# A change to a kernel

A Trainium2 kernel in Tile. Each change is traced through the code before it is run; then its result is given, and at the end why.

## The inputs

From the reference program:

~~~python
D_MODEL = 1024
BATCH = 1
SEQ = 256
DEPTH = 2
N_A_LAYERS = DEPTH // 2
N_B_LAYERS = DEPTH - N_A_LAYERS
CONV_WIDTH = 3
FFN_HIDDEN = -(-8 * D_MODEL // (3 * 256)) * 256
N_HEADS = 16
N_KV_GROUPS = 4
HEADS_PER_GROUP = N_HEADS // N_KV_GROUPS
HEAD_DIM = 64
L_CMP = 32
D_CMP = 16
L_SLC = 64
N_SEL = 16
WINDOW = 512
CMP_HIDDEN = 256
Q_BLOCK = 64
N_KV_SETS = 6
RMS_EPS = 1e-5
NEG_INF = -1e30
FORCE_BONUS = 1e4
DEPTH_2 = 1
ATTN_WIDTH = D_MODEL // 2
ATTN_HEAD_DIM = 64
N_ATTN_HEADS = ATTN_WIDTH // ATTN_HEAD_DIM
MLSTM_WIDTH = D_MODEL - ATTN_WIDTH
N_MLSTM_HEADS = 4
MLSTM_HEAD_DIM = MLSTM_WIDTH // N_MLSTM_HEADS
MLSTM_CHUNK = 64
CONV_WIDTH_2 = 4
DILATED_PATTERNS = ((128, 1), (512, 4), (2048, 16))
ATTN_BLOCK = 128
ATTN_SCALE = ATTN_HEAD_DIM ** -0.5
D_FF = ((8 * D_MODEL // 3 + 255) // 256) * 256
N_MOD = 6
RMS_EPS_2 = 1e-6
IN_COLS = sum(IN_SPLITS)
_drawn_inputs = setup_inputs
def setup_inputs(seed=0):
    out = dict(first_inputs(seed))
    for name, value in second_inputs(seed + 1).items():
        if name != "x":
            out[name + "_2"] = value
    return out
def setup_inputs(seed=0):
    import zlib
    import numpy as np
    out = dict(_drawn_inputs(seed))
    spreads = {}
    factors = {'kv_norm': 7.14,
     'cmp_pe_k': 8.0,
     'cmp_pe_v': 8.0,
     'b_norm': 8.0,
     'f_norm': 2.959,
     'g_mix_2': 4.337,
     'b_conv_2': 64.0,
     'b_igate_2': 200.0,
     'q_norm_g_2': 8.0,
     'k_norm_g_2': 8.0,
     'mlstm_norm_g_2': 19.65,
     'g_ffn_2': 4.078}
    for name, (base, spread) in spreads.items():
        noise = np.random.default_rng([zlib.crc32(name.encode()), seed]).standard_normal(out[name].shape)
        drawn = base * np.exp(spread * noise) if base else spread * noise
        out[name] = __import__('jax').numpy.asarray(drawn.astype(out[name].dtype))
    for name, factor in factors.items():
        out[name] = (out[name] * factor).astype(out[name].dtype)
    return out
~~~

## The kernel

This version passes the check below. Parts that the changes do not touch are left out, as marked.

~~~python
import math
from contextlib import ExitStack
import numpy as np
import concourse.bass as bass
import concourse.tile as tile
from concourse import mybir
from concourse._compat import with_exitstack
F32 = mybir.dt.float32
F32R = mybir.dt.float32r
AF = mybir.ActivationFunctionType
OP = mybir.AluOpType
AX = mybir.AxisListType
T, D, F = 256, 1024, 2816
# ... lines 14 to 16 left out
def _pieces():
    p = [("a_in", c, h) for c in (2, 4, 3, 5, 0, 1) for h in range(2)]
    p += [("a_out", c, h) for c in range(2) for h in range(2)]
    for j in range(NJ):
# ... lines 21 to 37 stand in the diff
         ("k_g", 1), ("cT", 8), ("pe_k", 16), ("pe_v", 16), ("b_if", 8)]
COL = {}
_o = 0
for _n, _w in _COLS:
    COL[_n] = slice(_o, _o + _w)
    _o += _w
NCOL = _o
# ... lines 45 to 52 left out
def _tables():
    t = np.zeros((128, NTAB), np.float32)
    q = np.arange(128)[:, None]
    k = np.arange(256)[None, :]
    t[:, TAB["ident"]] = np.eye(128)
    t[:, TAB["ones"]] = 1.0
    dist = q + 128 - k
    t[:, TAB["R"]] = np.where(dist >= 0, -dist, NEG)
    c = ((dist >= 0) & (dist <= 128)) * 1.0 + ((dist >= 0) & (dist % 4 == 0)) + ((dist >= 0) & (dist % 16 == 0))
    t[:, TAB["lnc"]] = np.where(c > 0, np.log(np.maximum(c, 1.0)), NEG)
    t[:, TAB["mask"]] = np.where(k >= q, 0.0, NEG)
    t[:, TAB["triu"]] = (k >= q) * 1.0
    rc = np.full((128, 2, 16), NEG)
    n = np.arange(15)[None, :]
    for b in range(2):
        tt = q + 128 * b
        rc[:, b, :15] = np.where(16 * n + 31 <= tt, 16 * n + 15.5 - tt, NEG)
    t[:, TAB["Rc"]] = rc.reshape(128, 32)
    t[:, TAB["slope"]] = np.array([SLOPES[h] for h in Q_ORDER])[None, :]
    for cc in range(8):
        for s in range(2):
# ... lines 74 to 80 stand in the diff
        nc = self.nc
        e = ctx.enter_context
        self.cn = e(tc.tile_pool(name="cn", bufs=1))
        self.wp = e(tc.tile_pool(name="wp", bufs=1))
        self.ac = e(tc.tile_pool(name="ac", bufs=1))
        self.ps = e(tc.tile_pool(name="ps", bufs=1, space=bass.MemoryType.PSUM))
        self.cfg = cfg
        self.cache, self.rawc = {}, {}
        self.x = [self.cn.tile([128, D], F32, name=f"x{b}") for b in range(2)]
        self.ident = self.cn.tile([128, 128], F32, name="ident")
        nc.scalar.dma_start(self.ident, tabs[:, :128])
        self.cols = self.cn.tile([128, NCOL], F32, name="cols")
        nc.scalar.dma_start(self.cols, cols)
        for b in range(2):
            for h in range(2):
                nc.sync.dma_start(self.x[b][:, h * 512:(h + 1) * 512],
                                  x[b * 128:(b + 1) * 128, h * 512:(h + 1) * 512])
            if b == 0:
# ... lines 99 to 106 stand in the diff
        s = TAB[n]
        return self.tabs[:, s.start - 128:s.stop - 128]
    def col(self, n, i=None, m=1):
        s = COL[n]
        return self.cols[:, s] if i is None else self.cols[:, s.start + i:s.start + i + m]
    def s4(self, name, shape=None, dt=F32):
        return self.ac.tile([128, 1056] if shape is None else shape, dt, name=name, tag="s4", bufs=self.cfg["s4"])
    def s2(self, name, shape=None, dt=F32):
        return self.ac.tile([128, 512] if shape is None else shape, dt, name=name, tag="s2", bufs=self.cfg["s2"])
    def s1(self, name, shape=None, dt=F32):
        return self.ac.tile([128, 256] if shape is None else shape, dt, name=name, tag="s1", bufs=self.cfg["s1"])
    def sm(self, name, w, bufs=4):
        return self.ac.tile([128, w], F32, name=name, tag=f"sm_{name}", bufs=bufs)
    def xt(self, name):
        return self.ac.tile([128, 8, 128], F32R, name=name, tag="xt", bufs=self.cfg["xt"])
    def pm(self, shape=None):
        return self.ps.tile(shape or [128, 512], F32, name="pm", tag="pm", bufs=self.cfg["mm"])
    def pa(self, shape=None):
        return self.ps.tile(shape or [128, 512], F32, name="pa", tag="pa", bufs=self.cfg["acc"])
    def pt(self, shape=None):
        return self.ps.tile(shape or [128, 4, 128], F32, name="pt", tag="pt", bufs=self.cfg["tp"])
# ... lines 128 to 134 stand in the diff
        return self.rawc[key]
    def split(self, hi, lo, src):
        self.nc.scalar.copy(hi, src)
        self.nc.vector.tensor_sub(lo, src, hi.bitcast(F32))
# ... lines 139 to 147 stand in the diff
    def mm3(self, ps, xh, xl, wh, wl, start, stop):
        mm = self.nc.tensor.matmul
        mm(ps, xh, wh, start=start, stop=False)
        mm(ps, xh, wl, start=False, stop=False)
# ... lines 152 to 163 stand in the diff
    def rstd_of(self, parts, eps):
        nc = self.nc
        t = self.sm("ms", 1)
        nc.vector.tensor_scalar(t, parts[:, 0:1], parts[:, 1:2], eps, op0=OP.add, op1=OP.add)
        r = self.sm("rstd", 1, bufs=8)
# ... lines 169 to 179 left out
    def xT_half(self, b, h, dst, gain=None, src=None, affine=None):
        nc = self.nc
        src = self.x[b] if src is None else src
        p = self.pt()
        for i in range(4):
            k = h * 4 + i
            nc.tensor.transpose(p[:, i, :], src[:, k * 128:(k + 1) * 128], self.ident)
        t = self.s2("xg", [128, 4, 128])
        if affine is None:
            nc.vector.tensor_mul(t, p, gain[:, h * 4:h * 4 + 4].unsqueeze(2).to_broadcast([128, 4, 128]))
# ... lines 190 to 197 stand in the diff
        for h in range(2):
            self.xT_half(b, h, dst, gain, src, affine)
        return dst
    def norm(self, gain, eps, post=None):
        X, R, parts = {}, {}, {}
        def after(b, h, bank):
# ... lines 204 to 209 left out
            self.xT_half(b, h, X[b], gain)
            self.squares(b, parts[b], h)
            if h == 1:
                r = self.rstd_of(parts[b], eps)
                R[b] = post(r) if post else r
# ... lines 215 to 221 stand in the diff
            hs = slice(h * 512, (h + 1) * 512)
            xs = self.x[b][:, hs]
            if gate is None:
                nc.vector.tensor_add(xs, xs, bank)
            else:
                t = self.s2("gy")
                nc.vector.tensor_mul(t, bank, gate[:, hs])
                nc.vector.tensor_add(xs, xs, t)
            self.squares(b, parts[b][:, :2], h)
            if fin is not None:
                nc.vector.tensor_mul(xs, xs, fin[:, hs])
                self.squares(b, parts[b][:, 2:], h)
            if h == 0:
                return
            r = self.rstd_of(parts[b], eps)
            rr = r
            if fin is not None:
                t, u = self.sm("ms", 1), self.sm("ms", 1)
                nc.vector.tensor_add(t, parts[b][:, 2:3], parts[b][:, 3:4])
                nc.vector.tensor_scalar(t, t, r, r, op0=OP.mult, op1=OP.mult)
                nc.vector.tensor_scalar(t, t, 1.0e-6, None, op0=OP.add)
                nc.gpsimd.tensor_tensor(u, t, self.mhalf[:, 0:1], op=OP.pow)
                rr = self.sm("rstd", 1, bufs=8)
                nc.vector.tensor_mul(rr, r, u)
            xn = self.s4("xn", [128, D])
            X[b] = self.xt("xh"), self.xt("xl")
            for k in range(2):
                ks = slice(k * 512, (k + 1) * 512)
# ... lines 250 to 257 stand in the diff
        hts = {}
        def gu(b, j):
            p = self.pm()
            self.proj(p, x[b], f"gu{layer}", j)
            t = self.s1("th")
            nc.scalar.activation(t, p[:, :256], AF.Tanh, scale=0.5 if rs is None else rs[b][0])
            sg = self.s1("sg")
            nc.vector.scalar_tensor_tensor(sg, t, 1.0, p[:, :256], op0=OP.add, op1=OP.mult)
            h = self.s1("hh")
            nc.vector.scalar_tensor_tensor(h, sg, 0.5 if rs is None else rs[b][1], p[:, 256:], op0=OP.mult,
                                           op1=OP.mult)
            q = self.pt([128, 2, 128])
            for i in range(2):
                nc.tensor.transpose(q[:, i, :], h[:, i * 128:(i + 1) * 128], self.ident)
            hh, hl = self.s1("hth", [128, 2, 128], F32R), self.s1("htl", [128, 2, 128], F32R)
            self.split(hh, hl, q)
            hts[b, j] = (hh, hl)
        def dn(b, j):
            hh, hl = hts.pop((b, j))
            last = j == NJ - 1
            for n, i in ((0, 0), (0, 1), (1, 0), (1, 1)) if last else ((0, 0), (1, 0), (0, 1), (1, 1)):
                hi, lo = self.w((f"dn{layer}", j, 0), i)
                self.mm3(acc[b][n], hh[:, i, :], hl[:, i, :], hi[:, n * 512:(n + 1) * 512],
                         lo[:, n * 512:(n + 1) * 512], j == 0 and i == 0, last and i == 1)
                if last and i == 1:
                    after(b, n, acc[b][n])
        for j in range(NJ):
# ... lines 285 to 293 stand in the diff
                between(j)
        dn(1, NJ - 1)
    def rs_of(self, r):
        a = self.sm("rsa", 1)
        b = self.sm("rsb", 1)
# ... lines 299 to 307 left out
        first, X, RS = self.norm(self.col("a_norm"), 1e-5, post)
# ... lines 309 to 316 left out
        Y = [(self.xt("yh"), self.xt("yl")) for b in range(2)]
# ... lines 318 to 355 left out
    def outproj(self, Y, name, after):
        for c in range(2):
            for b in range(2):
                p = self.pa()
                self.proj(p, Y[b], name, c)
                after(b, c, p)
    def nsa(self, X, R, after):
        nc = self.nc
        tp, cp = nc.tensor.transpose, nc.scalar.copy
        XD = [self.s4("xd", [128, 4, 240]) for _ in range(2)]
# ... lines 366 to 372 stand in the diff
            for b in range(2):
                p = self.pm()
                self.proj(p, X[b], "kv", c)
                if c == 0:
# ... lines 377 to 394 left out
                else:
                    i = c - 1
                    t = self.s2("ksb", [128, 256])
                    nc.scalar.activation(t, p[:, :256], AF.Copy, scale=R[b])
                    nc.vector.tensor_scalar(V[b][:, i, :], p[:, 256:], R[b], None, op0=OP.mult)
                    q = self.pt([128, 2, 128])
# ... lines 401 to 486 stand in the diff
            nc.vector.tensor_scalar(mx, mx, -1.0e20, None, op0=OP.max)
            nc.vector.tensor_sub(sc, sc, mx.unsqueeze(2).to_broadcast([128, 16, 15]))
            nc.scalar.activation(sc, sc, AF.Exp)
            sw = self.sm("csw", 16)
            nc.vector.tensor_reduce(sw, sc, AX.X, OP.add)
# ... lines 492 to 495 left out
            nc.gpsimd.memset(pc, 0.0)
            nc.vector.tensor_mul(pc.rearrange("p g i n -> p (g i) n")[:, :, :15], sc,
                                 sw.unsqueeze(2).to_broadcast([128, 16, 15]))
# ... lines 499 to 506 stand in the diff
                hs = slice(s * 64, s * 64 + 64)
                sp = self.pa([128, 2, nk])
                nc.tensor.matmul(sp, QT[b][hs, c, :], KT[hs, c // 4, :, :nk], start=True, stop=True)
                P = self.s2("P", [128, 2, nk])
                nm, sums = self.sm("nm", 2), self.sm("sums", 2)
# ... lines 512 to 522 left out
            def turn(c, s, b=b):
                P, nb = st[c, s], b + 1
                q = self.pt([128, 2, nb, 128])
                for r in range(2):
                    for k in range(nb):
                        tp(q[:, r, k, :], P[:, r, k * 128:(k + 1) * 128], self.ident)
# ... lines 529 to 552 stand in the diff
        t = self.sm("cs0", 8, bufs=1)
        self.cs = self.sm("cs", 8, bufs=1)
        nc.scalar.activation(t, self.col("cT"), AF.Tanh, scale=0.5)
        nc.vector.tensor_scalar(t, t, 0.5, 0.5, op0=OP.mult, op1=OP.add)
        nc.vector.tensor_mul(self.cs, t, self.col("cT"))
        self.mod = self.sm("mod", 48, bufs=1)
        self.gt = [self.cn.tile([128, D], F32, name=f"gt{i}") for i in range(2)]
# ... lines 560 to 577 left out
            nc.vector.tensor_copy(self.mod[:, n * 4:n * 4 + 4], p[:, :4])
    def affine(self, shift, scale, gain):
        g = self.sm("G", 8, bufs=2)
# ... lines 581 to 597 stand in the diff
            e, u, d, l = (self.sm(n, 4, bufs=2) for n in ("ge_", "gu_", "gd_", "gl_"))
            V.scalar_tensor_tensor(d, f, -1.0, f, op0=OP.mult, op1=OP.max)
            nc.scalar.activation(e, d, AF.Exp, scale=-1.0)
            V.tensor_scalar(u, e, 1.0, None, op0=OP.add)
            nc.scalar.activation(l, u, AF.Ln)
            V.tensor_scalar(d, u, -1.0, None, op0=OP.add)
            V.tensor_sub(d, e, d)
            V.reciprocal(u, u)
            V.tensor_mul(d, d, u)
            V.tensor_add(l, l, d)
# ... lines 608 to 644 stand in the diff
        for i in range(2):
            nc.gpsimd.memset(CI[i][:, :, 0:3], 0.0)
        qgs = self.sm("qgs", 1, bufs=1)
        V.tensor_scalar(qgs, self.col("q_g"), 0.125, None, op0=OP.mult)
        VA, VM, OG = {}, {}, {}
        Y = [(self.xt("zh"), self.xt("zl")) for b in range(2)]
# ... lines 651 to 708 left out
        def attend(b):
            nk, nb = 128 * (b + 1), b + 1
            st, ops = {}, {}
            def scores(c):
                sps = [self.pa([128, nk]) for _ in range(2)]
                P = self.s2("P", [128, 2, nk])
# ... lines 715 to 734 left out
            def values(c):
                if c == 0:
                    ops[0] = self.pm([128, 4, 128])
                for s in range(2):
                    h = 2 * c + s
                    for k in range(nb):
                        mm(ops[0][s * 64:s * 64 + 64, c, :], VA[k][:, h * 64:(h + 1) * 64], st[c][:, s, k, :],
                           start=k == 0, stop=k == nb - 1)
                if c == 3:
                    self.split(Y[b][0][:, :4, :], Y[b][1][:, :4, :], ops[0])
            self.pipeline([(c,) for c in range(4)], (scores, turn, values), (0, 1, 2))
# ... lines 746 to 752 stand in the diff
                    cp(t, p)
                    q = self.pt()
                    for i in range(4):
                        tp(q[:, i, :], t[:, i * 128:(i + 1) * 128], self.ident)
# ... lines 757 to 762 left out
                elif c in (0, 1):
# ... lines 764 to 774 left out
                    for i in range(4):
                        tp(q[:, i, :], t[:, i * 128:(i + 1) * 128], self.ident)
                    nc.scalar.activation((QA if c == 0 else KA)[:, :, tb], q, AF.Copy,
                                         scale=qgs if c == 0 else self.col("k_g"))
                elif c == 2:
# ... lines 780 to 790 stand in the diff
        for c in (0, 1, 2):
            chunk(c)
        for b in range(2):
            attend(b)
        for c in range(2):
            for b in range(2):
                p = self.pa()
# ... lines 798 to 806 stand in the diff
    after, X, RS = n.norm(n.col("f_norm0"), 1e-5, n.rs_of)
    n.mixer_a(after)
    if stop == 1:
        return dump()
    n.ada_setup()
    after, X1, R1 = n.norm(n.col("kv_norm"), 1e-5)
    n.ffn(0, X, RS, after, between=lambda j: n.ada(j // 2) if j % 2 == 1 else None)
    if stop == 2:
        return dump()
    after, X, RS = n.norm(n.col("f_norm1"), 1e-5, n.rs_of)
    n.nsa(X1, R1, after)
    if stop == 3:
        return dump()
# ... lines 820 to 826 stand in the diff
        if j == 7:
# ... lines 828 to 837 stand in the diff
        hs = slice(h * 512, (h + 1) * 512)
        t = n.s2("gy")
        nc.vector.tensor_mul(t, bank, n.gt[1][:, hs])
# ... lines 841 to 848 stand in the diff
    return w.reshape(2, 4, 128, 512).transpose(0, 2, 1, 3).reshape(2, 128, 2048)
def _down(w, j):
    return w[j * 256:(j + 1) * 256].reshape(2, 128, 1024).transpose(1, 0, 2).reshape(128, 2048)
def _w1(w):
    return w.reshape(2, 16, 64, 256).transpose(0, 2, 1, 3).reshape(128, 2, 2048).transpose(1, 0, 2)
def _layout(i):
    i = {k: np.asarray(v) for k, v in i.items()}
# ... lines 856 to 863 stand in the diff
    for (n, c, h), at in PIECES.items():
# ... lines 865 to 871 stand in the diff
            wall[at] = _down(gu[int(n[2])][2], c)
        else:
            wall[at:at + 2] = _w1(i["cmp_" + n[:2] + "_" + n[2]])
    def fm(v):
        return v.reshape(-1, 128).T
    cols = np.zeros((128, NCOL), np.float32)
    def pe(v):
        return v.reshape(2, 16, 64).transpose(0, 2, 1).reshape(128, 16)
    vals = {"a_norm": fm(i["a_norm"][0]), "f_norm0": fm(i["f_norm"][0]), "kv_norm": fm(i["kv_norm"]),
            "b_norm": fm(i["b_norm"][0]), "f_norm1": fm(i["f_norm"][1]), "g_mix": fm(i["g_mix_2"][0]),
            "g_ffn": fm(i["g_ffn_2"][0]), "a_conv": fm(i["a_conv"][0]), "w_conv": fm(i["w_conv_2"][0]),
            "b_conv": fm(i["b_conv_2"][0]), "mlstm_g": fm(i["mlstm_norm_g_2"][0]),
            "q_g": np.tile(i["q_norm_g_2"][0], 2)[:, None], "k_g": np.tile(i["k_norm_g_2"][0], 2)[:, None],
            "cT": fm(i["c_2"][0]), "pe_k": pe(i["cmp_pe_k"]), "pe_v": pe(i["cmp_pe_v"]),
# ... lines 886 to 898 stand in the diff
    from concourse.bass_utils import run_bass_kernel_spmd as _run
    nc = _bacc.Bacc("TRN2", target_bir_lowering=False, num_devices=1)
    arrays, args = {}, []
    for name, a in _layout(inputs).items():
        arrays[f"in_{name}_dram"] = a
        args.append(nc.dram_tensor(f"in_{name}_dram", a.shape, mybir.dt.from_np(a.dtype), kind="ExternalInput").ap())
    args.append(nc.dram_tensor("out_0_dram", (T, D), F32, kind="ExternalOutput").ap())
# ... lines 906 to 909 left out
~~~

## The check

Each version is built for the chip and then run in the instruction-level simulator with its race detector on. The run must end, and the outputs must be finite and agree with the reference within bounds. A version can fail by a data race, a semaphore race, a deadlock, NaN or inf, wrong values, a read of memory that it has not written, or a refusal by the build. The simulator fills memory that was never written with NaN and refuses most reads of bytes that still belong to an earlier tile. Tile gives a tile its slot at its first write; tiles of one tag take their slots in the order in which the code first writes them, while other ready work may be reordered; a deadlock over slots is found when the kernel is built.

## Change 1, to the kernel above

~~~diff
--- before.py
+++ after.py
@@ -21,17 +21,18 @@
         p += [("gu0", j, h) for h in range(2)] + [("dn0", j, 0)]
     p += [("kv", c, h) for c in range(3) for h in range(2)]
     p += [("w1k", 0, h) for h in range(2)] + [("w1v", 0, h) for h in range(2)]
-    p += [("qg", c, h) for c in range(2) for h in range(2)]
+    p += [("qg", c, h) for c in range(3) for h in range(2)]
     p += [("wo", c, h) for c in range(2) for h in range(2)]
     for j in range(NJ):
         p += [("gu1", j, h) for h in range(2)] + [("dn1", j, 0)]
     p += [("ada", c, h) for c in range(12) for h in range(2)]
-    p += [("w_in", c, h) for c in range(7) for h in range(2)]
+    p += [("w_in", c, h) for c in range(8) for h in range(2)]
     p += [("w_out", c, h) for c in range(2) for h in range(2)]
     for j in range(NJ):
         p += [("gu2", j, h) for h in range(2)] + [("dn2", j, 0)]
     return {k: i for i, k in enumerate(p)}
 PIECES = _pieces()
+WIDTH = {("qg", 1): 304, ("qg", 2): 256, ("w_in", 6): 264, ("w_in", 7): 256}
 Q_ORDER = [4 * (2 * (c // 4) + s) + c % 4 for c in range(8) for s in range(2)]
 _COLS = [("a_norm", 8), ("f_norm0", 8), ("kv_norm", 8), ("b_norm", 8), ("f_norm1", 8), ("g_mix", 8),
          ("g_ffn", 8), ("a_conv", 24), ("w_conv", 32), ("b_conv", 8), ("mlstm_g", 4), ("q_g", 1),
@@ -74,7 +75,7 @@
             t[s * 64:(s + 1) * 64, TAB["qscale"].start + cc] = 0.125 / SLOPES[Q_ORDER[2 * cc + s]]
     return t
 class Net:
-    def __init__(self, ctx, tc, wall, cols, tabs, gates, w2, rows, x, out, stop=99, cfg=None):
+    def __init__(self, ctx, tc, wall, cols, tabs, w2, rows, x, out, stop=99, cfg=None):
         self.tc, self.nc = tc, tc.nc
         self.wall, self.rows, self.xin, self.out, self.stop = wall, rows, x, out, stop
         cfg = dict(dict(raw=3, hl=9, xt=4, s4=6, s2=13, s1=10, mm=2, acc=4, tp=2), **(cfg or {}))
@@ -99,8 +100,7 @@
                 self.raw(("a_in", 2, 0), parts=2)
         self.tabs = self.cn.tile([128, NTAB - 128], F32, name="tabs")
         self.tabs_in = tabs
-        self.g48 = self.cn.tile([128, 8, 56], F32, name="g48")
-        self.gates_in, self.w2_in = gates, w2
+        self.w2_in = w2
         self.mhalf = self.cn.tile([128, 8], F32, name="mhalf")
         nc.gpsimd.memset(self.mhalf, -0.5)
     def tab(self, n):
@@ -128,7 +128,7 @@
     def raw(self, key, parts=1):
         if key not in self.rawc:
             t = self.wp.tile([128, 2048], F32, name="raw", tag="raw", bufs=self.cfg["raw"])
-            n = 2048 // parts
+            n = 4 * WIDTH.get(key[:2], 512) // parts
             for i in range(parts):
                 self.nc.sync.dma_start(t[:, i * n:(i + 1) * n], self.wall[PIECES[key]][:, i * n:(i + 1) * n])
             self.rawc[key] = t
@@ -139,9 +139,10 @@
     def w(self, key, sub):
         k = key + (sub,)
         if k not in self.cache:
-            r = self.raw(key)[:, sub * 1024:(sub + 1) * 1024]
-            hi = self.wp.tile([128, 1024], F32R, name="hi", tag="hi", bufs=self.cfg["hl"])
-            lo = self.wp.tile([128, 1024], F32R, name="lo", tag="lo", bufs=self.cfg["hl"])
+            n = 2 * WIDTH.get(key[:2], 512)
+            r = self.raw(key)[:, sub * n:(sub + 1) * n]
+            hi = self.wp.tile([128, n], F32R, name="hi", tag="hi", bufs=self.cfg["hl"])
+            lo = self.wp.tile([128, n], F32R, name="lo", tag="lo", bufs=self.cfg["hl"])
             self.split(hi, lo, r)
             self.cache[k] = (hi, lo)
         return self.cache[k]
@@ -152,12 +153,15 @@
         mm(ps, xl, wh, start=False, stop=stop)
     def proj(self, ps, x, wname, c, kts=range(8), ends=(0, 7)):
         xh, xl = x
+        n = WIDTH.get((wname, c), 512)
         for kt in kts:
             hi, lo = self.w((wname, c, kt // 4), (kt % 4) // 2)
-            o = (kt % 2) * 512
-            self.mm3(ps, xh[:, kt, :], xl[:, kt, :], hi[:, o:o + 512], lo[:, o:o + 512], kt == ends[0], kt == ends[1])
-    def pipeline(self, items, stages, lags):
+            o = (kt % 2) * n
+            self.mm3(ps, xh[:, kt, :], xl[:, kt, :], hi[:, o:o + n], lo[:, o:o + n], kt == ends[0], kt == ends[1])
+    def pipeline(self, items, stages, lags, hooks={}):
         for i in range(len(items) + lags[-1]):
+            if i in hooks:
+                hooks[i]()
             for f, lag in zip(stages, lags):
                 if 0 <= i - lag < len(items):
                     f(*items[i - lag])
@@ -190,8 +194,12 @@
         else:
             for i in range(4):
                 k = h * 4 + i
-                nc.vector.tensor_scalar(t[:, i, :], p[:, i, :], affine[0][:, k:k + 1], affine[1][:, k:k + 1],
-                                        op0=OP.mult, op1=OP.add)
+                if i % 2:
+                    nc.scalar.activation(t[:, i, :], p[:, i, :], AF.Identity, scale=affine[0][:, k:k + 1],
+                                         bias=affine[1][:, k:k + 1])
+                else:
+                    nc.vector.tensor_scalar(t[:, i, :], p[:, i, :], affine[0][:, k:k + 1], affine[1][:, k:k + 1],
+                                            op0=OP.mult, op1=OP.add)
         self.split(dst[0][:, h * 4:h * 4 + 4, :], dst[1][:, h * 4:h * 4 + 4, :], t)
     def xT(self, b, gain=None, src=None, affine=None):
         dst = self.xt("xh"), self.xt("xl")
@@ -215,7 +223,7 @@
         return after, X, R
     def norm_mod(self, aff, eps, gate=None, fin=None):
         nc = self.nc
-        X, parts = {}, {}
+        X, parts, later = {}, {}, []
         def after(b, h, bank):
             if h == 0:
                 parts[b] = self.sm("parts4", 4)
@@ -250,8 +258,11 @@
                 nc.vector.tensor_scalar(xn[:, ks], self.x[b][:, ks], rr, None, op0=OP.mult)
                 self.xT_half(b, k, X[b], src=xn, affine=aff)
             if fin is not None:
+                later.append((b, r))
+        def finish():
+            for b, r in later:
                 nc.vector.tensor_scalar(self.x[b], self.x[b], r, None, op0=OP.mult)
-        return after, X
+        return after, X, finish
     def ffn(self, layer, x, rs, after, between=None):
         nc = self.nc
         acc = [[self.pa() for _ in range(2)] for _ in range(2)]
@@ -285,9 +296,9 @@
             gu(0, j)
             if j:
                 dn(0, j - 1)
-            gu(1, j)
             if j == NJ - 1:
                 dn(0, j)
+            gu(1, j)
             if j:
                 dn(1, j - 1)
             if between:
@@ -366,7 +377,6 @@
         KT = self.s4("kT", [128, 2, 2, 256])
         V = [self.s2("v", [128, 2, 256]) for _ in range(2)]
         QT = [self.s4("qT", [128, 8, 128]) for _ in range(2)]
-        nc.scalar.dma_start(self.g48, self.gates_in)
         w2 = self.s2("w2", [128, 2, 2, 128])
         nc.scalar.dma_start(w2, self.w2_in)
         for c in range(3):
@@ -401,86 +411,91 @@
                     for g in range(2):
                         tp(q[:, g, :], t[:, g * 128:(g + 1) * 128], self.ident)
                     cp(KT[:, :, i, b * 128:(b + 1) * 128], q)
-        KC = self.sm("kc", 60, bufs=1)
+        KC = self.sm("kc", 64, bufs=1)
         VC = self.s2("vc", [128, 2, 2, 128])
+        nc.gpsimd.memset(KC, 0.0)
         nc.gpsimd.memset(VC, 0.0)
-        def compress():
-            for s in range(2):
-                hp = self.pa([128, 2, 60])
+        def compress(s):
+            xh, xl = self.xt("xdh"), self.xt("xdl")
+            xh = xh.rearrange("p a b -> p (a b)")[:, :960]
+            xl = xl.rearrange("p a b -> p (a b)")[:, :960]
+            self.split(xh, xl, XD[s].rearrange("p g t -> p (g t)"))
+            hp = self.pm([128, 256])
+            for l in range(16):
+                hi, lo = self.w(("w1k" if s == 0 else "w1v", 0, l // 8), (l % 8) // 4)
+                o = (l % 4) * 256
+                self.mm3(hp[:60, :], xh[:, l::16], xl[:, l::16], hi[:, o:o + 256], lo[:, o:o + 256], l == 0, l == 15)
+            th, hid = self.s1("cth"), self.s1("chid")
+            nc.scalar.activation(th[:60, :], hp[:60, :], AF.Tanh, scale=0.5)
+            nc.vector.tensor_scalar(th[:60, :], th[:60, :], 0.5, 0.5, op0=OP.mult, op1=OP.add)
+            nc.vector.tensor_mul(hid[:60, :], th[:60, :], hp[:60, :])
+            q = self.pt([128, 2, 60])
+            for hh in range(2):
+                tp(q[:, hh, :], hid[:60, hh * 128:(hh + 1) * 128], self.ident[:60, :60])
+            h3 = self.sm("hidT", 120, bufs=2).rearrange("p (a c) -> p a c", a=2)
+            cp(h3, q)
+            if s == 0:
+                kp = self.pm([128, 60])
                 for hh in range(2):
-                    for l in range(16):
-                        w = self.raw(("w1k" if s == 0 else "w1v", 0, l // 8))
-                        nc.tensor.matmul(hp[:, hh, :], w[:, (l % 8) * 256 + hh * 128:(l % 8) * 256 + hh * 128 + 128],
-                                         XD[s][:, :, l::16], start=l == 0, stop=l == 15)
-                th = self.sm("cth", 120, bufs=2)
-                nc.scalar.activation(th, hp.rearrange("p a b -> p (a b)"), AF.Tanh, scale=0.5)
-                hid = self.sm("chid", 120, bufs=2)
-                nc.vector.tensor_scalar(th, th, 0.5, 0.5, op0=OP.mult, op1=OP.add)
-                nc.vector.tensor_mul(hid, th, hp.rearrange("p a b -> p (a b)"))
-                h3 = hid.rearrange("p (a c) -> p a c", a=2)
-                if s == 0:
-                    kp = self.pa([128, 60])
+                    nc.tensor.matmul(kp, w2[:, 0, hh, :], h3[:, hh, :], start=hh == 0, stop=hh == 1)
+                for k in range(2):
+                    ks = slice(k * 64, (k + 1) * 64)
+                    nc.vector.tensor_copy(KC[ks].rearrange("p (a s n) -> p a s n", a=2, s=2)[:, :, k, :15],
+                                          kp[ks].rearrange("p (a s n) -> p a s n", a=2, s=2)[:, :, k])
+            else:
+                vr = self.s2("vr", [128, 2, 2, 2, 2, 32])
+                nc.gpsimd.memset(vr, 0.0)
+                for hh in range(2):
+                    nc.vector.tensor_copy(vr[:, hh, :, :, :, :15],
+                                          h3[:, hh].rearrange("p (a s n) -> p a s n", a=2, s=2).unsqueeze(2)
+                                          .to_broadcast([128, 2, 2, 2, 15]))
+                vp = self.pm([128, 2, 64])
+                for a in range(2):
                     for hh in range(2):
-                        nc.tensor.matmul(kp, w2[:, 0, hh, :], h3[:, hh, :], start=hh == 0, stop=hh == 1)
-                    nc.vector.tensor_copy(KC, kp)
-                else:
-                    vr = self.s2("vr", [128, 2, 2, 2, 2, 32])
-                    nc.gpsimd.memset(vr, 0.0)
-                    for hh in range(2):
-                        nc.vector.tensor_copy(vr[:, hh, :, :, :, :15],
-                                              h3[:, hh].rearrange("p (a s n) -> p a s n", a=2, s=2).unsqueeze(2)
-                                              .to_broadcast([128, 2, 2, 2, 15]))
-                    vp = self.pa([128, 2, 64])
-                    for a in range(2):
-                        for hh in range(2):
-                            nc.tensor.matmul(vp[:, a, :], vr[:, hh, a].rearrange("p c s n -> p (c s n)"),
-                                             w2[:, 1, hh, :64], start=hh == 0, stop=hh == 1)
-                    for c2 in range(2):
-                        for k in range(2):
-                            ps = slice(c2 * 64 + k * 32, c2 * 64 + k * 32 + 32)
-                            nc.vector.tensor_copy(VC[ps, :, c2, k * 64:(k + 1) * 64], vp[ps])
-        GE = {}
-        gh, gl = self.s2("gh", [128, 8, 56], F32R), self.s2("gl", [128, 8, 56], F32R)
-        self.split(gh, gl, self.g48)
-        for b in range(2):
-            X[b] = self.xT(b, self.col("b_norm"))
-            p = self.pm([128, 48])
-            for kt in range(8):
-                self.mm3(p, X[b][0][:, kt], X[b][1][:, kt], gh[:, kt, :48], gl[:, kt, :48], kt == 0, kt == 7)
-            nr = self.sm("nr", 1)
-            nc.vector.tensor_scalar(nr, R[b], -1.0, None, op0=OP.mult)
-            e = self.sm("ge", 48, bufs=2)
-            nc.scalar.activation(e, p, AF.Exp, scale=nr)
-            nc.vector.tensor_scalar(e, e, 1.0, None, op0=OP.add)
-            GE[b] = e.rearrange("p (h c) -> p h c", c=3)
+                        nc.tensor.matmul(vp[:, a, :], vr[:, hh, a].rearrange("p c s n -> p (c s n)"),
+                                         w2[:, 1, hh, :64], start=hh == 0, stop=hh == 1)
+                for c2 in range(2):
+                    for k in range(2):
+                        ps = slice(c2 * 64 + k * 32, c2 * 64 + k * 32 + 32)
+                        nc.vector.tensor_copy(VC[ps, :, c2, k * 64:(k + 1) * 64], vp[ps])
+        X, GE = {}, {}
         def query(c, b):
             p = self.pm()
-            self.proj(p, X[b], "qg", c)
+            self.proj(p[:, :WIDTH.get(("qg", c), 512)], X[b], "qg", c)
+            if c == 1:
+                nr = self.sm("nr", 1)
+                nc.vector.tensor_scalar(nr, R[b], -1.0, None, op0=OP.mult)
+                e = self.sm("ge", 48, bufs=2)
+                nc.scalar.activation(e, p[:, 256:304], AF.Exp, scale=nr)
+                nc.vector.tensor_scalar(e, e, 1.0, None, op0=OP.add)
+                GE[b] = e.rearrange("p (h c) -> p h c", c=3)
+            n, k = (4, 0) if c == 0 else (2, 2 + 2 * c)
             t = self.s2("qsb")
-            nc.scalar.activation(t, p, AF.Copy, scale=R[b])
+            nc.scalar.activation(t[:, :n * 128], p[:, :n * 128], AF.Copy, scale=R[b])
             q = self.pt()
-            for i in range(4):
+            for i in range(n):
                 tp(q[:, i, :], t[:, i * 128:(i + 1) * 128], self.ident)
-            nc.vector.tensor_mul(QT[b][:, c * 4:c * 4 + 4, :], q, self.tab("qscale")[:, c * 4:c * 4 + 4]
-                                 .unsqueeze(2).to_broadcast([128, 4, 128]))
+            nc.vector.tensor_mul(QT[b][:, k:k + n, :], q[:, :n], self.tab("qscale")[:, k:k + n]
+                                 .unsqueeze(2).to_broadcast([128, n, 128]))
+        X[0] = self.xT(0, self.col("b_norm"))
+        query(1, 0)
+        X[1] = self.xT(1, self.col("b_norm"))
+        query(1, 1)
+        compress(0)
         query(0, 0)
+        compress(1)
         query(0, 1)
-        compress()
-        query(1, 0)
-        Y = {}
-        for b in range(2):
-            nk = 128 * (b + 1)
-            Y[b] = (self.xt("oh"), self.xt("ol"))
+        query(2, 0)
+        Y, PCT = {}, {}
+        def cmp_branch(b):
+            sp = self.pa([128, 8, 2, 16])
+            for c in range(8):
+                nc.tensor.matmul(sp[:, c], QT[b][:, c, :], KC[:, (c // 4) * 32:(c // 4) * 32 + 32],
+                                 start=True, stop=True)
             sc = self.s1("sc", [128, 16, 15])
             Rc = self.tab("Rc").rearrange("p (b n) -> p b n", b=2)[:, b, :15]
-            for s in range(2):
-                sp = self.pa([128, 8, 16])
-                for c in range(8):
-                    g = 2 * (c // 4) + s
-                    hs = slice(s * 64, s * 64 + 64)
-                    nc.tensor.matmul(sp[:, c, :15], QT[b][hs, c, :], KC[hs, g * 15:(g + 1) * 15], start=True, stop=True)
-                nc.vector.tensor_add(sc.rearrange("p (c s) n -> p c s n", s=2)[:, :, s], sp[:, :, :15],
-                                     Rc.unsqueeze(1).to_broadcast([128, 8, 15]))
+            nc.vector.tensor_add(sc, sp.rearrange("p c s n -> p (c s) n")[:, :, :15],
+                                 Rc.unsqueeze(1).to_broadcast([128, 16, 15]))
             nc.vector.tensor_mul(sc, sc, self.tab("slope").unsqueeze(2).to_broadcast([128, 16, 15]))
             mx = self.sm("cmx", 16)
             nc.vector.tensor_reduce(mx, sc, AX.X, OP.max)
@@ -499,8 +514,11 @@
             q = self.pt()
             for g in range(4):
                 tp(q[:, g, :], pc[:, g].rearrange("p i n -> p (i n)"), self.ident)
-            PC = self.s2("pcT", [128, 4, 128])
-            cp(PC, q)
+            PCT[b] = self.s2("pcT", [128, 4, 128])
+            cp(PCT[b], q)
+        for b in range(2):
+            nk = 128 * (b + 1)
+            Y[b] = (self.xt("oh"), self.xt("ol"))
             ops, st = {}, {}
             def scores(c, s, b=b, nk=nk):
                 h = 4 * (2 * (c // 4) + s) + c % 4
@@ -529,24 +547,25 @@
                 PT = self.s2("PT", [128, 2, nb, 128])
                 cp(PT, q)
                 st[c, s] = PT
-            def values(c, s, b=b, PC=PC):
+            def values(c, s, b=b):
                 g, i, nb, PT = 2 * (c // 4) + s, c % 4, b + 1, st.pop((c, s))
                 if c % 4 == 0 and s == 0:
                     ops[0] = self.pm([128, 4, 128])
                 o = ops[0][s * 64:s * 64 + 64, i, :]
-                if s == 0:
-                    nc.tensor.matmul(ops[0][:, i, :], VC[:, c // 4, c % 2, :], PC[:, c // 2, :], start=True, stop=False,
-                                     skip_group_check=True)
                 for r in range(2):
                     for k in range(nb):
-                        nc.tensor.matmul(o, V[k][:, r, g * 64:(g + 1) * 64], PT[:, r, k, :], start=False,
-                                         stop=r == 1 and k == nb - 1, skip_group_check=True)
+                        nc.tensor.matmul(o, V[k][:, r, g * 64:(g + 1) * 64], PT[:, r, k, :],
+                                         start=r == 0 and k == 0, stop=False, skip_group_check=True)
+                if s == 1:
+                    nc.tensor.matmul(ops[0][:, i, :], VC[:, c // 4, c % 2, :], PCT[b][:, c // 2, :], start=False,
+                                     stop=True, skip_group_check=True)
                 if i == 3 and s == 1:
                     cs = slice(c - 3, c + 1)
                     self.split(Y[b][0][:, cs, :], Y[b][1][:, cs, :], ops[0])
-            self.pipeline([(c, s) for c in range(8) for s in range(2)], (scores, turn, values), (0, 2, 3))
+            hooks = {1: lambda b=b: cmp_branch(b)}
             if b == 0:
-                query(1, 1)
+                hooks[5] = lambda: query(2, 1)
+            self.pipeline([(c, s) for c in range(8) for s in range(2)], (scores, turn, values), (0, 2, 3), hooks)
         self.outproj(Y, "wo", after)
     def ada_setup(self):
         nc = self.nc
@@ -581,17 +600,12 @@
         self.nc.vector.tensor_scalar(g, self.mod[:, scale * 8:scale * 8 + 8], 1.0, None, op0=OP.add)
         self.nc.vector.tensor_mul(g, g, gain)
         return g, self.mod[:, shift * 8:shift * 8 + 8]
-    def mixer_b(self, X, after):
+    def mixer_b(self, X, after, finish):
         nc = self.nc
         tp, cp, mm = nc.tensor.transpose, nc.scalar.copy, nc.tensor.matmul
         V = nc.vector
-        gh, gl = self.s2("gh", [128, 8, 56], F32R), self.s2("gl", [128, 8, 56], F32R)
-        self.split(gh, gl, self.g48)
         gi, sp = {}, {}
-        for b in range(2):
-            p = self.pm([128, 8])
-            for kt in range(8):
-                self.mm3(p, X[b][0][:, kt], X[b][1][:, kt], gh[:, kt, 48:], gl[:, kt, 48:], kt == 0, kt == 7)
+        def gates(b, p):
             gi[b] = self.sm("gi", 8, bufs=2)
             V.tensor_add(gi[b], p, self.col("b_if"))
             f = gi[b][:, 4:8]
@@ -608,37 +622,37 @@
             V.tensor_scalar(d, f, -1.0, 0.0, op0=OP.mult, op1=OP.max)
             sp[b] = self.sm("sp", 4, bufs=2)
             V.tensor_add(sp[b], l, d)
-        triu = self.tab("triu")
-        rp = self.pa([128, 2, 256])
-        for kind in range(2):
+        nM, ac, eG = self.s1("nM"), self.sm("acol", 8, bufs=1), self.sm("eG", 8, bufs=1)
+        def gate_rows():
+            triu = self.tab("triu")
+            rp = self.pa([128, 2, 256])
+            for kind in range(2):
+                for b in range(2):
+                    o = rp[0:4, kind, b * 128:(b + 1) * 128]
+                    if kind == 0:
+                        mm(o, gi[b][:, 0:4], self.ident, start=True, stop=False)
+                    for k in range(b + 1):
+                        mm(o, sp[k], triu[:, (b - k) * 128:(b - k) * 128 + 128], start=kind == 1 and k == 0, stop=k == b)
+            bufs = [self.s2(f"scan{i}") for i in range(3)]
+            for t in bufs:
+                nc.gpsimd.memset(t[0:4, 0:128], 0.0)
+            V.tensor_copy(bufs[0][0:4, 128:384], rp[0:4, 0, :])
+            src = 0
+            for i in range(8):
+                d = 1 << i
+                dst = 1 + i % 2
+                V.tensor_max(bufs[dst][0:4, 128:384], bufs[src][0:4, 128:384], bufs[src][0:4, 128 - d:384 - d])
+                src = dst
+            M = bufs[src][0:4, 128:384]
+            G = self.s1("G")
+            V.tensor_scalar(nM[0:4, :], M, -1.0, None, op0=OP.mult)
+            V.tensor_add(G[0:4, :], rp[0:4, 1, :], nM[0:4, :])
+            q = self.pt([128, 2, 2, 4])
             for b in range(2):
-                o = rp[0:4, kind, b * 128:(b + 1) * 128]
-                if kind == 0:
-                    mm(o, gi[b][:, 0:4], self.ident, start=True, stop=False)
-                for k in range(b + 1):
-                    mm(o, sp[k], triu[:, (b - k) * 128:(b - k) * 128 + 128], start=kind == 1 and k == 0, stop=k == b)
-        bufs = [self.s2(f"scan{i}") for i in range(3)]
-        for t in bufs:
-            nc.gpsimd.memset(t[0:4, 0:128], 0.0)
-        V.tensor_copy(bufs[0][0:4, 128:384], rp[0:4, 0, :])
-        src = 0
-        for i in range(8):
-            d = 1 << i
-            dst = 1 + i % 2
-            V.tensor_max(bufs[dst][0:4, 128:384], bufs[src][0:4, 128:384], bufs[src][0:4, 128 - d:384 - d])
-            src = dst
-        M = bufs[src][0:4, 128:384]
-        nM, G = self.s1("nM"), self.s1("G")
-        V.tensor_scalar(nM[0:4, :], M, -1.0, None, op0=OP.mult)
-        V.tensor_add(G[0:4, :], rp[0:4, 1, :], nM[0:4, :])
-        q = self.pt([128, 2, 2, 4])
-        for b in range(2):
-            tp(q[:, 0, b, :], bufs[0][0:4, 128 + b * 128:256 + b * 128], self.ident[0:4, 0:4])
-            tp(q[:, 1, b, :], G[0:4, b * 128:(b + 1) * 128], self.ident[0:4, 0:4])
-        ac = self.sm("acol", 8, bufs=1)
-        eG = self.sm("eG", 8, bufs=1)
-        V.tensor_copy(ac, q[:, 0].rearrange("p a b -> p (a b)"))
-        nc.scalar.activation(eG, q[:, 1].rearrange("p a b -> p (a b)"), AF.Exp)
+                tp(q[:, 0, b, :], bufs[0][0:4, 128 + b * 128:256 + b * 128], self.ident[0:4, 0:4])
+                tp(q[:, 1, b, :], G[0:4, b * 128:(b + 1) * 128], self.ident[0:4, 0:4])
+            V.tensor_copy(ac, q[:, 0].rearrange("p a b -> p (a b)"))
+            nc.scalar.activation(eG, q[:, 1].rearrange("p a b -> p (a b)"), AF.Exp)
         CI = [self.s4(f"ci{i}", [128, 4, 259]) for i in range(2)]
         QK = [self.s4(f"qk{i}", [128, 4, 256]) for i in range(2)]
         QA, KA = self.s4("qa", [128, 4, 256]), self.s4("ka", [128, 4, 256])
@@ -746,7 +760,7 @@
         def chunk(c):
             for b in range(2):
                 p = self.pm()
-                self.proj(p, X[b], "w_in", c)
+                self.proj(p[:, :WIDTH.get(("w_in", c), 512)], X[b], "w_in", c)
                 tb = slice(b * 128, (b + 1) * 128)
                 if c in (3, 4):
                     t = self.s2("cin")
@@ -780,11 +794,18 @@
                     VA[b] = self.s2("va")
                     cp(VA[b], p)
                 else:
-                    OG[b] = self.s2("og")
-                    nc.scalar.activation(OG[b], p, AF.Tanh, scale=0.5)
-                    V.tensor_scalar(OG[b], OG[b], 1.0, None, op0=OP.add)
-        for c in (3, 4, 5, 6):
+                    if c == 6:
+                        gates(b, p[:, 256:264])
+                        OG[b] = self.s2("og")
+                    o = OG[b][:, (c - 6) * 256:(c - 5) * 256]
+                    nc.scalar.activation(o, p[:, :256], AF.Tanh, scale=0.5)
+                    V.tensor_scalar(o, o, 1.0, None, op0=OP.add)
+        for c in (6, 3, 4, 5):
             chunk(c)
+            if c == 6:
+                gate_rows()
+                finish()
+        chunk(7)
         for b in range(2):
             for pr in range(2):
                 mlstm(b, pr)
@@ -798,9 +819,9 @@
                 self.proj(p, Y[b], "w_out", c, kts=(4, 5, 6, 7, 0, 1, 2, 3), ends=(4, 3))
                 after(b, c, p)
 @with_exitstack
-def kernel_body(ctx, tc, wall, cols, tabs, gates, w2, rows, x, out, stop=99, cfg=None):
+def kernel_body(ctx, tc, wall, cols, tabs, w2, rows, x, out, stop=99, cfg=None):
     nc = tc.nc
-    n = Net(ctx, tc, wall, cols, tabs, gates, w2, rows, x, out, stop, cfg)
+    n = Net(ctx, tc, wall, cols, tabs, w2, rows, x, out, stop, cfg)
     def dump():
         for b in range(2):
             nc.sync.dma_start(out[b * 128:(b + 1) * 128, :], n.x[b])
@@ -820,7 +841,7 @@
     fin = n.s4("fin", [128, D])
     nc.scalar.dma_start(fin, bass.AP(tensor=rows.tensor, offset=rows.offset, ap=[[0, 128], [1, D]]))
     hook = {}
-    after, X1 = n.norm_mod(hook, 1e-5, fin=fin)
+    after, X1, finish = n.norm_mod(hook, 1e-5, fin=fin)
     def between(j):
         if j < 7:
             n.ada(5 + j)
@@ -828,10 +849,11 @@
             hook[0], hook[1] = n.affine(0, 1, n.col("g_mix"))
     n.ffn(1, X, RS, after, between)
     if stop in (4, 5):
+        finish()
         return dump()
     aff = n.affine(3, 4, n.col("g_ffn"))
-    after, X = n.norm_mod(aff, 1e-6, gate=n.gt[0])
-    n.mixer_b(X1, after)
+    after, X, _ = n.norm_mod(aff, 1e-6, gate=n.gt[0])
+    n.mixer_b(X1, after, finish)
     if stop == 6:
         return dump()
     def last(b, h, bank):
@@ -841,8 +863,12 @@
         nc.vector.tensor_add(t, t, n.x[b][:, hs])
         nc.sync.dma_start(out[b * 128:(b + 1) * 128, hs], t)
     n.ffn(2, X, None, last)
-def _proj(w, c):
-    return w[:, c * 512:(c + 1) * 512].reshape(2, 4, 128, 512).transpose(0, 2, 1, 3).reshape(2, 128, 2048)
+def _proj(w, cols):
+    w = w[:, cols]
+    n = w.shape[1]
+    out = np.zeros((2, 128, 2048), np.float32)
+    out[:, :, :4 * n] = w.reshape(2, 4, 128, n).transpose(0, 2, 1, 3).reshape(2, 128, 4 * n)
+    return out
 def _gu(wg, wu, j):
     s = slice(j * 256, (j + 1) * 256)
     w = np.concatenate([wg[:, s], wu[:, s]], axis=1)
@@ -856,8 +882,12 @@
     wall = np.empty((len(PIECES), 128, 2048), np.float32)
     qg = i["b_w_qg"][0]
     qcols = np.concatenate([np.arange(h * 64, (h + 1) * 64) for h in Q_ORDER])
-    src = {"a_in": i["a_w_in"][0], "a_out": i["a_w_out"][0], "kv": i["w_kv"], "qg": qg[:, qcols],
+    src = {"a_in": i["a_w_in"][0], "a_out": i["a_w_out"][0], "kv": i["w_kv"], "qg": qg,
            "wo": i["b_w_o"][0][qcols], "ada": i["w_ada_2"][0], "w_in": i["w_in_2"][0], "w_out": i["w_out_2"][0]}
+    gcols = np.concatenate([1024 + 3 * h + np.arange(3) for h in Q_ORDER])
+    special = {("qg", 0): qcols[:512], ("qg", 1): np.concatenate([qcols[512:768], gcols]), ("qg", 2): qcols[768:],
+               ("w_in", 6): np.concatenate([np.arange(3072, 3328), np.arange(3584, 3592)]),
+               ("w_in", 7): np.arange(3328, 3584)}
     gu = {0: (i["f_w_gu"][0][:, :F], i["f_w_gu"][0][:, F:], i["f_w_down"][0]),
           1: (i["f_w_gu"][1][:, :F], i["f_w_gu"][1][:, F:], i["f_w_down"][1]),
           2: (i["w_gate_2"][0], i["w_up_2"][0], i["w_down_2"][0])}
@@ -865,7 +895,7 @@
         if h:
             continue
         if n in src:
-            wall[at:at + 2] = _proj(src[n], c)
+            wall[at:at + 2] = _proj(src[n], special.get((n, c), slice(c * 512, (c + 1) * 512)))
         elif n.startswith("gu"):
             wall[at:at + 2] = _gu(gu[int(n[2])][0], gu[int(n[2])][1], c)
         elif n.startswith("dn"):
@@ -886,13 +916,10 @@
             "b_if": np.tile(np.concatenate([i["b_igate_2"][0], i["b_fgate_2"][0]])[None], (128, 1))}
     for n, v in vals.items():
         cols[:, COL[n]] = v
-    gcols = np.concatenate([1024 + 3 * h + np.arange(3) for h in Q_ORDER])
-    gates = np.concatenate([qg[:, gcols], i["w_in_2"][0][:, 3584:]], axis=1)
-    gates = np.ascontiguousarray(gates.reshape(8, 128, 56).transpose(1, 0, 2))
     w2 = np.stack([np.concatenate([i["cmp_w2_k"]] * 2, axis=1), np.concatenate([i["cmp_w2_v"]] * 2, axis=1)])
     w2 = np.ascontiguousarray(w2.reshape(2, 2, 128, 128).transpose(2, 0, 1, 3))
     rows = np.concatenate([i["final_norm"], i["b_ada_2"][0]])[None]
-    return {"wall": wall, "cols": cols, "tabs": _tables(), "gates": gates, "w2": w2,
+    return {"wall": wall, "cols": cols, "tabs": _tables(), "w2": w2,
             "rows": np.ascontiguousarray(rows), "x": np.ascontiguousarray(i["x"][0])}
 def kernel(**inputs):
     import concourse.bacc as _bacc
~~~

### Trace

1. Hunks in order.
- `PIECES` gains `qg` 2 and `w_in` 7; `WIDTH` gives 304, 256, 264, 256.
- `Net`: `gates` and `g48` removed.
- `raw`, `w`, `proj`: DMA width 4·W, `hi`/`lo` width 2·W, offset `(kt % 2) * n`; `pipeline` gains `hooks`.
- `xT_half`: odd `i` moves to ScalarE, reading `p` (tag `pt`).
- `norm_mod`: the scaling of `self.x[b]` is deferred to `finish`.
- `ffn`: the last `dn(0, j)` moves before `gu(1, j)`.
- `nsa`: `compress(s)` uses float32r `xh`, `xl` (tag `xt`), `hp`, `kp`, `vp` (tag `pm`); `KC` has 64 columns; gates come from `query(1, b)`; `cmp_branch` becomes a hook; `values` gets new start flags.
- `mixer_b`: `gates`, `gate_rows`, chunk order 6, 3, 4, 5, 7.
- `kernel_body`, `_proj`, `_layout`: arguments and column lists.

2. Widths. For `("qg", 1)`, `raw` loads 1216 columns; `w` takes `n = 608`, so sub 1 reads 608:1216; `proj` uses offsets 0 and 304, ending at 608. `_proj` packs `4 * n` columns as (kt, n), the same order. For `("w_in", 6)`: 1056 loaded, halves of 528. No read goes past the loaded columns.

3. `xT_half`. Do ScalarE and VectorE collide on the bank of `p`? Both read one tile, and Tile serializes two engines on the same bank within a tensor, so the pair is ordered. Scale and bias are `[128, 1]` SBUF pointers, and `p * scale + bias` equals the old `tensor_scalar`.

4. `finish`. The scaling now runs after `gate_rows()` in `mixer_b`. In the printed lines `self.x` is next read in `after` of the final `w_out` projection, which comes later; `X1` was built from `xn`. `r` sits in tag `sm_rstd` with `bufs=8`. Between `r` of b = 0 and `finish` the allocations are `rr`, `r`, `rr`, three of eight, in the printed lines.

5. `ffn`, last j = 10 (2816/256 = 11): `gu(0,10)`, `dn(0,9)`, `dn(0,10)`, `gu(1,10)`, `dn(1,9)`, `dn(1,10)`. Do the `xt` slots block? `dn(0,10)` calls `after(0, ·)`, which first writes two new `xt` tiles. With `xt=4`, `x[0]` and `x[1]` hold all four; `gu(0,10)` was the last reader of `x[0]`, so its two slots are free. `after(1, ·)` follows `gu(1,10)`, which frees `x[1]`. In `hi`/`lo` (`hl=9`): `gu` j = 10 holds 4 entries, `dn` 9 and 10 hold 2 each, 8 of 9. `after` touches only `self.x[0]`, not `x[1]`.

6. `xt` in `nsa`. The incoming `X` holds four slots until the `kv` loop ends, after which `X, GE = {}, {}` drops it. `xT(0)` and `xT(1)` then take 2 + 2 = 4 slots. `compress(0)` follows:
`xh, xl = self.xt("xdh"), self.xt("xdl")`
`self.split(xh, xl, XD[s]...)`
The first write needs a fifth `xt` slot. `X[0]` is released only after `query(2, 0)`, `X[1]` only after `query(2, 1)`. Tile may reorder ready work, so the question is whether `query(0, 0)` and `query(2, 0)` can run while `compress(0)` waits.

7. Those queries against tag order. `query(0, 0)` begins with `p = self.pm()`, first written by the matmuls in `proj`. In code order the `pm` tiles are: `p` of `query(1,0)`, `p` of `query(1,1)`, `hp` and `kp` of `compress(0)`, `p` of `query(0,0)`, `hp` and `vp` of `compress(1)`, `p` of `query(0,1)`, `p` of `query(2,0)`. Tiles of one tag are first written in the order in which the code writes them. So `p` of `query(0,0)` waits for the first write of `hp`. That write is `self.mm3(hp[:60, :], xh[:, l::16], ...)` at l = 0, which reads `xh`. `xh` waits for an `xt` slot, which waits for the release of `X[0]` or `X[1]`, and both are read by queries whose `p` come after `hp`. The chain is closed.

8. Does `xt` have more slots than 4? The printed default is `xt=4`, unchanged, and `cfg=None` is the default of `kernel_body`; the call at lines 906 to 909 is left out. The count agrees with the old code: there `compress` took no `xt` tile, and `Y[0]` took the slots of `X[0]` after `query(1, 0)`, with `query(1, 1)` before `Y[1]`, a peak of exactly 4. The new code needs 6 at `compress(0)`. The incoming `X` cannot help, as its slots are the ones the new `X[0]`, `X[1]` took.

9. Remaining places. `hp[:60, :]` takes a stationary `xh[:, l::16]` of 960/16 = 60 columns, index g·15 + n, the order of the old `XD[s][:, :, l::16]`. The Trainium skill does not say whether a strided 60-column float32r stationary operand is accepted. `KC` is zeroed, then partitions `k*64` get group 2a + k at columns a·32 + k·16, so the full-height matmul in `cmp_branch` picks head half s correctly; `sp` is 256 fp32, within a bank.

10. `cmp_branch(0)` fires at i = 1, after `query(2, 0)` has completed `QT[0]`; `values` first reads `PCT[b]` at item 1, i = 4. `query(2, 1)` at i = 5 precedes `cmp_branch(1)`.

11. `values` flags. The Trainium skill, page "PSUM — Partial Sum Buffer", states that a first matmul clears written-bits over the bank on the quadrants it writes. (c, 0) starts on partitions 0–63, (c, 1) on 64–127, so the second start leaves the first group's bits set; the closing 128-partition matmul adds on both. Item (c+1, 0) clears bits only after column block c is finished, and data stays.

12. `mixer_b`. `gates(b, p[:, 256:264])` runs for both b inside `chunk(6)`, before `gate_rows` reads `gi`, `sp`. `OG[b]` gets 0:256 at c = 6 and 256:512 at c = 7, both before `mlstm`. Lines 651 to 708 are left out.

13. Weighing. The slot cycle of steps 6 to 8 (`xdh` → release of `X` → `p` of later queries → `hp` → `xdh`) holds on every schedule with `xt=4` and is found at build time, before any value is computed. An operand refusal in step 9 is only possible. The forecast is a deadlock over the `xt` slots at `compress(0)`.

Verdict before the run: it deadlocks (chance of passing: 6 in 100).

### Result

The version deadlocked.

~~~text
DeadlockException: Deadlock detected!
Tile xdh_2943 (needed by I-2945, InstTensorCopy from kernel.py::137) is waiting for a slot of tag 'xt' of pool 'ac' (bufs=4); all of that tag's slots are held by xh_2811, xh_2887, xl_2812, xl_2888.
Tile hi_3107 (needed by I-3109, InstTensorCopy from kernel.py::137) is waiting for a slot of tag 'hi' (without tag= or offset=, a tile's tag is its name) of pool 'wp' (bufs=9); all of that tag's slots are held by hi_2950, hi_2966, hi_2984, hi_3000, hi_3034, hi_3044, hi_3056, hi_3066, hi_3091.
Tile raw_3236 (needed by I-3237, InstDMACopy from kernel.py::133) is waiting for a slot of tag 'raw' (without tag= or offset=, a tile's tag is its name) of pool 'wp' (bufs=3); all of that tag's slots are held by raw_3089, raw_3123, raw_3214.
If the tiles on a line above must be live at the same time, raise bufs= for their tag or give some of them another tag.
  line 933, in kernel: with tile.TileContext(nc) as tc:
~~~

## Trying a fix

Steps 6 to 8 found this fault: `xdh_2943` is the fifth `xt` tile, with `bufs=4` held by `xh_2811`, `xl_2812`, `xh_2887` and `xl_2888`, the new `X[0]` and `X[1]`. Both `compress` calls must precede `X[1]`. The `hi` and `raw` lines are queued behind it.

~~~diff
--- before.py
+++ after.py
@@ -478,11 +478,11 @@
             nc.vector.tensor_mul(QT[b][:, k:k + n, :], q[:, :n], self.tab("qscale")[:, k:k + n]
                                  .unsqueeze(2).to_broadcast([128, n, 128]))
+        compress(0)
         X[0] = self.xT(0, self.col("b_norm"))
         query(1, 0)
+        compress(1)
         X[1] = self.xT(1, self.col("b_norm"))
         query(1, 1)
-        compress(0)
         query(0, 0)
-        compress(1)
         query(0, 1)
         query(2, 0)
~~~

At most four `xt` tiles must now live together: `X[0]` beside the pair of one `compress`, then beside `X[1]`. Each `compress` pair frees without any later query. Between the two `query(1, ·)` calls, `hi` needs four entries for `qg` and four for `w1v`, eight of nine. No space is added. The main risk is a fault hidden behind the build failure, such as the strided float32r stationary operand or the left-out lines of `mixer_b`. Chance of passing: 77 in 100.

The patched version passed the check.

The run confirms that the new order gives every `xt` tile a slot and the right values; it was not run on a chip. "Both `compress` calls must precede `X[1]`" is too strong: a place after `query(2, 0)`, the last reader of `X[0]`, or another tag would also free the count. The patch cures the fault and gives up the alternation of `compress` with `query(0, 0)` and `query(0, 1)`.

## Why change 1 failed

A slot returns after its tile's last reader, and by the check's stated rule tiles of one tag are first written in code order. A wait is therefore endless when the holders' last readers stand behind the waiting tile's consumers in another tag. The message does not name the `pm` link of step 7; it follows from that rule and the printed order, and it is enough to close the cycle. The earlier `compress` took no `xt` tile: its matmuls read `XD[s]` directly.

On a chip. The build stops while the instructions are being ordered, so no program exists and nothing reaches a chip.

The trace in hindsight. Steps 6 and 7 decided it, and they hold.

Step 8 rested on the left-out call for `xt=4`; the message prints `bufs=4`. Step 5 took 11 trips and the `xt` writes in `norm`'s `after` from left-out lines (those in `norm_mod`'s `after` are printed), and steps 4 and 12 rested on left-out parts of `mixer_b`.

Step 9's doubt over the strided operand `xh[:, l::16]` is settled for the build and the simulator: the patched version keeps it, still on an `xt` tile. On a chip it is not run.

To carry over. When a change adds a scratch tile to an existing pool tag, count that tag's live tiles at its first write against `bufs`. If the tag is full, check whether the holders' last readers wait for the new tile's consumers, through data or through the write order of a tag.
